# A change to a kernel

A Trainium2 kernel in Tile. Each change is traced through the code before it is run; then its result is given, and at the end why.

## The inputs

From the reference program:

~~~python
D_MODEL = 1024
BATCH = 1
SEQ = 2048
DEPTH = 1
MIX_WIDTH = D_MODEL
SSD_WIDTH = MIX_WIDTH // 2
SSD_HEADDIM = 64
SSD_HEADS = SSD_WIDTH // SSD_HEADDIM
SSD_GROUPS = 2
SSD_STATE = 128
SSD_CONV = 5
SSD_CHUNK = 128
RWKV_WIDTH = MIX_WIDTH - SSD_WIDTH
RWKV_HEADSIZE = 64
RWKV_HEADS = RWKV_WIDTH // RWKV_HEADSIZE
DECAY_LORA = 64
ICLR_LORA = 64
GATE_LORA = 128
D_FF = 4 * D_MODEL
ALPHA = float((2 * DEPTH) ** 0.25)
BETA = float((8 * DEPTH) ** -0.25)
LN_EPS = 1e-5
RMS_EPS = 1e-5
GN_EPS = 64e-5
SSD_XBC = SSD_WIDTH + 2 * SSD_GROUPS * SSD_STATE
SSD_COLS = SSD_WIDTH + SSD_XBC + 2 * SSD_HEADS
RWKV_COLS = 3 * RWKV_WIDTH + DECAY_LORA + ICLR_LORA + GATE_LORA
IN_COLS = SSD_COLS + RWKV_COLS
kernel_name = "hymba_ssd_rwkv7_deepnorm_encoder"
_first_inputs = setup_inputs
_narrow_inputs = setup_inputs
~~~

The reference program's inputs, by name, type and shape:

~~~text
x: float32 [1, 2048, 1024]
ln0_g: float32 [1024]
ln0_b: float32 [1024]
w_in: float32 [1, 1024, 3344]
conv_w: float32 [1, 5, 1024]
conv_b: float32 [1, 1024]
dt_bias: float32 [1, 2, 8]
a_log: float32 [1, 2, 8]
d_skip: float32 [1, 8]
ssd_norm_g: float32 [1, 512]
mu_rwkv: float32 [1, 1792]
w0: float32 [1, 2, 512]
w_up: float32 [1, 2, 64, 512]
a0: float32 [1, 2, 512]
a_up: float32 [1, 2, 64, 512]
g_up: float32 [1, 128, 512]
k_k: float32 [1, 512]
k_a: float32 [1, 512]
r_k: float32 [1, 8, 64]
lnx_g: float32 [1, 512]
lnx_b: float32 [1, 512]
w_out: float32 [1, 1024, 1024]
ln1_g: float32 [1, 1024]
ln1_b: float32 [1, 1024]
w_fc: float32 [1, 1024, 4096]
w_proj: float32 [1, 4096, 1024]
ln2_g: float32 [1, 1024]
ln2_b: float32 [1, 1024]
~~~

## The kernel

This version passes the check below. Parts that the changes do not touch are left out, as marked.

~~~python
from contextlib import ExitStack
import numpy as np
import concourse.bass as bass
import concourse.tile as tile
from concourse import mybir
from concourse._compat import with_exitstack
F32 = mybir.dt.float32
F32R = mybir.dt.float32r
AF = mybir.ActivationFunctionType
ALU = mybir.AluOpType
PSUM = bass.MemoryType.PSUM
DRAM = bass.MemoryType.DRAM
P = 128
T = 2048
D = 1024
NT = T // P
KC = D // P
NB = T // 512
DFF = 4096
UN = T // P
ALPHA = float(2 ** 0.25)
LN_EPS = 1e-5
RMS_EPS = 1e-5
GN_EPS = 64e-5
KAPPA = float(np.exp(np.float64(-0.5)))
_PP = {}
_n = 0
for _name, _w in (("convw", 40), ("convb", 8), ("mu", 14), ("w0", 8), ("a0", 8), ("k_k", 4), ("k_a", 4),
                  ("r_k", 4), ("lnx_g", 4), ("lnx_b", 4), ("ng", 4), ("dskip", 4)):
    _PP[_name] = _n
    _n += _w
NPP = _n
C_ID, C_MU, C_ML, C_MLX, C_ONE, C_BLK, C_HSEL, C_N = 0, 128, 256, 384, 512, 640, 768, 770
R_CEN, R_LMASK, R_OFF, R_HALF, R_I32, R_IDQ, R_N = 0, 128, 256, 320, 322, 354, 482
def _consts():
    c = np.zeros((P, C_N), np.float32)
    r = np.zeros((P, R_N), np.float32)
    i = np.arange(P)
    c[:, C_ID:C_ID + P] = np.eye(P)
    c[:, C_MU:C_MU + P] = i[:, None] <= i[None, :]
    c[:, C_ML:C_ML + P] = i[:, None] >= i[None, :]
    c[:, C_MLX:C_MLX + P] = i[:, None] < i[None, :]
    c[:, C_ONE:C_ONE + P] = 1.0
    same = (i[:, None] // 64) == (i[None, :] // 64)
    c[:, C_BLK:C_BLK + P] = same
    c[:, C_HSEL] = i < 64
    c[:, C_HSEL + 1] = i >= 64
    r[:, R_CEN:R_CEN + P] = np.eye(P) - same / 64.0
    s, t = i % 64, np.arange(64)
    r[:, R_LMASK:R_LMASK + 64] = s[:, None] < t[None, :]
    r[:, R_LMASK + 64:R_LMASK + 128] = s[:, None] <= t[None, :]
    r[:, R_OFF:R_OFF + 64] = (s[:, None] // 32 == t[None, :] // 32) & (s[:, None] % 32 < 16) & (t[None, :] % 32 >= 16)
    r[:, R_HALF:R_HALF + 2] = (i[:, None] // 16) % 2 == np.arange(2)[None, :]
    r[:, R_I32:R_I32 + 32] = i[:, None] % 32 == np.arange(32)[None, :]
    q = np.zeros((2, 64, 8, 16), np.float32)
    for s in range(16):
        q[s % 2, :, s // 2, s] = 1.0
    r[:, R_IDQ:R_IDQ + P] = q.reshape(P, P)
    return c, r
def _pack(a):
    pp = np.zeros((P, NPP), np.float32)
    def put(name, cols):
        pp[:, _PP[name]:_PP[name] + cols.shape[1]] = cols
    ch = lambda v: np.asarray(v).reshape(-1, P).T
    put("convw", np.asarray(a["conv_w"][0]).T.reshape(8, P, 5).transpose(1, 0, 2).reshape(P, 40))
    put("convb", ch(a["conv_b"][0]))
    put("mu", ch(a["mu_rwkv"][0]))
    put("w0", ch(a["w0"][0]))
    put("a0", ch(a["a0"][0]))
    for n in ("k_k", "k_a", "r_k", "lnx_g", "lnx_b"):
        put(n, ch(np.asarray(a[n][0]).reshape(-1)))
    put("ng", ch(a["ssd_norm_g"][0]))
    put("dskip", ch(np.repeat(np.asarray(a["d_skip"][0]), 64)))
    return pp
DMS = (1, 1, 1, 1)
DCS = (1, 1, 0, 1, 1, 0)
PN = 3
PCN = 1
PYN = 1
PGN = 2
PH = 0.3
ML = 0.5
IL = 0.0
KP = 0
DP = 0
PS = 0
IH = 0.4
RORD = (0, 4, 1, 5, 8, 2, 9, 6, 3, 7, 10, 11)
G0 = 2
EVB = {'u': 2, 'sg': 2, 'acc': 2, 'o': 4, 'ld': 3}
XB = 5
NS = 1
ES = 0
SS = 0
R0 = 1.0
R1 = 1.0
R2 = 1.0
OG = 1
FA = 19
FL = 0.4
FH = 1.0
CA = 1
TA = 1
L0 = 0
P0 = 0
HL = 2
CUTS = ([3, 6, 9, 12], [3, 6, 9, 12], [3, 6, 9, 12], [3, 6, 9, 12])
FB = 1
DM2 = (1, 1, 1, 0)
DC2 = (1, 1, 0, 1, 1, 0)
U2 = 17
FE = 1
B_G = 3
B_2 = 2
LR = 0.5
LD = 2
NZ = 2
PC = 0
PM = 0
PI = 0
PP_ = 0
RATE = 4.0
SR = 48.0
NU = 4
AH = 3
MG = 1
class K:
    pass
def setup(k, ctx, tc, I, out, dbg):
    nc = tc.nc
    k.tc, k.nc, k.I, k.out, k.dbg = tc, nc, I, out, dbg
    k.cp = ctx.enter_context(tc.tile_pool(name="consts", bufs=1))
    k.dr = ctx.enter_context(tc.tile_pool(name="scratch", bufs=1, space=DRAM))
    k.cst = k.cp.tile([P, C_N], F32, name="cst")
    nc.sync.dma_start(k.cst, I["consts"])
    k.pp = k.cp.tile([P, NPP], F32, name="pp")
    nc.sync.dma_start(k.pp, I["pp"])
    k.ident = k.cst[:, C_ID:C_ID + P]
    k.eps = k.cp.tile([P, 3], F32, name="eps")
    for j, e in enumerate((LN_EPS, 4.0 * RMS_EPS, GN_EPS)):
        nc.vector.memset(k.eps[:, j:j + 1], e)
    k.mu1 = k.cp.tile([P, 14], F32, name="mu1")
    k.muh = k.cp.tile([P, 14], F32, name="muh")
    mu = k.pp[:, _PP["mu"]:_PP["mu"] + 14]
    nc.vector.tensor_scalar(k.mu1, mu, -1.0, 1.0, ALU.mult, ALU.add)
    nc.vector.tensor_scalar(k.muh, mu, 0.5, None, ALU.mult)
    for name, w in (("convw", 48), ("w0", 16)):
        part = k.pp[:, _PP[name]:_PP[name] + w]
        nc.vector.tensor_scalar(part, part, 0.5, None, ALU.mult)
    k.kah = k.cp.tile([P, 4], F32, name="kah")
    nc.vector.tensor_scalar(k.kah, k.pp[:, _PP["k_a"]:_PP["k_a"] + 4], 0.5, None, ALU.mult)
    k.ka1 = k.cp.tile([P, 4], F32, name="ka1")
    nc.vector.tensor_scalar(k.ka1, k.kah, -1.0, 1.0, ALU.mult, ALU.add)
    k.kkh = k.cp.tile([P, 4], F32, name="kkh")
    nc.vector.tensor_scalar(k.kkh, k.pp[:, _PP["k_k"]:_PP["k_k"] + 4], 0.5, None, ALU.mult)
    k.dtraw = k.cp.tile([P, NT, 16], F32, name="dtraw")
    halo = k.cp.tile([P, 22, 4], F32, name="halo")
    k.halo = {kd: halo[:, j] for j, kd in enumerate([("conv", i) for i in range(8)] + [("rw", i) for i in range(14)])}
    k.hD = [k.dr.tile([P, D], F32, name=f"hD{i}") for i in range(NT)]
    k.xg = [k.dr.tile([4, P, T], F32, name=f"xg{g}") for g in range(2)]
    k.zg = [k.dr.tile([2, P, T], F32, name=f"zg{g}") for g in range(2)]
    k.ysD = [k.dr.tile([2, P, T], F32, name=f"ysD{g}") for g in range(2)]
    k.rk = [k.dr.tile([6, P, T], F32, name=f"rk{g}") for g in range(2)]
    k.bkD = [[k.dr.tile([4, P, T], F32, name=f"bk{g}{d}") for d in range(2)] for g in range(2)]
    k.loD = [k.dr.tile([P, T], F32, name=f"loD{i}") for i in range(2)]
    k.aD = [[k.dr.tile([2, P, T], F32, name=f"aD{g}{d}") for d in range(2)] for g in range(2)]
    k.eD = [[k.dr.tile([2, P, UN * 257], F32, name=f"eD{g}{d}") for d in range(2)] for g in range(2)]
    k.pend = k.cp.tile([P, 2, 2, 2, UN, 2], F32, name="pend")
    k.bD = [k.dr.tile([2, P, T], F32, name=f"bD{g}") for g in range(2)]
    k.gD = [k.dr.tile([2, P, T], F32, name=f"gD{g}") for g in range(2)]
    k.yaD = [k.dr.tile([4, P, T], F32, name=f"yaD{g}") for g in range(2)]
    k.sst = k.cp.tile([P, 2, NT], F32, name="sst")
    k.yS = [k.dr.tile([2, P, T], F32, name=f"yS{g}") for g in range(2)]
    k.yR = [k.dr.tile([2, P, T], F32, name=f"yR{g}") for g in range(2)]
    k.yD = [y[g][i] for y in (k.yS, k.yR) for g in range(2) for i in range(2)]
def ppc(k, name, j):
    c = _PP[name] + j
    return k.pp[:, c:c + 1]
def row_bcast(ap, n):
    return ap.rearrange("(o n) -> o n", o=1).broadcast_to([P, n])
def ln_stats(k, pool, x, eps):
    nc = k.nc
    st = pool.tile([P, 2, 6], F32, name="ln_st")
    for h in range(2):
        nc.vector.bn_stats(st[:, h], x[:, 512 * h:512 * h + 512])
    mv = pool.tile([P, 2], F32, name="ln_mv")
    nc.vector.bn_aggr(mv, st)
    sd = pool.tile([P, 1], F32, name="ln_sd")
    nc.scalar.activation(sd, mv[:, 1:2], AF.Sqrt, bias=eps)
    rs = pool.tile([P, 1], F32, name="ln_rs")
    nc.vector.reciprocal(rs, sd)
    return mv[:, 0:1], rs
def transpose_split(k, src, hi, lo, tok, eng=None):
    nc = k.nc
    for q in range(2):
        pt = k.bank(4, P)
        for j in range(4):
            c = 4 * q + j
            nc.tensor.transpose(pt[:, j], src[:, c * P:(c + 1) * P], k.ident)
        nc.scalar.copy(hi[:, 4 * q:4 * q + 4, tok:tok + P], pt)
        (eng or nc.vector).tensor_tensor(lo[:, 4 * q:4 * q + 4, tok:tok + P], pt, hi[:, 4 * q:4 * q + 4, tok:tok + P], ALU.subtract)
BASE = {"rw": 1552, "dt": 1536, "conv": 512, "z": 0}
class Projection:
    def __init__(self, k, wp, ev):
        self.k, self.wp, self.ev = k, wp, ev
    def weights(self, kind, i):
        k, nc, wp = self.k, self.k.nc, self.wp
        col = BASE[kind] + P * i
        wh = wp.tile([P, KC, P], F32R, name="wh")
        wl = wp.tile([P, KC, P], F32R, name="wl")
        for q in range(2):
            cs = slice(4 * q, 4 * q + 4)
            w = self.tile("ld")[:, :512].rearrange("p (c m) -> p c m", c=4)
            nc.sync.dma_start(w, k.I["w_in"][512 * q:512 * q + 512, col:col + P].rearrange("(c p) m -> p c m", p=P))
            nc.scalar.copy(wh[:, cs], w)
            nc.gpsimd.tensor_tensor(wl[:, cs], w, wh[:, cs], ALU.subtract)
        return wh, wl
    def matmuls(self, w, hh, hl):
        k, nc = self.k, self.k.nc
        wh, wl = w
        pt = k.psg.tile([P, 512], F32, name=k.psg_name)
        for c in range(KC):
            nc.tensor.matmul(pt, wh[:, c], hh[:, c], start=(c == 0), stop=False)
            nc.tensor.matmul(pt, wl[:, c], hh[:, c], start=False, stop=False)
            nc.tensor.matmul(pt, wh[:, c], hl[:, c], start=False, stop=(c == KC - 1))
            if c % 2:
                yield pt
    def tile(self, name):
        return self.ev.tile([P, 518], F32, name=name, bufs=EVB[name])
    def halo(self, kind, i, n, pt, left, right):
        k, nc = self.k, self.k.nc
        u = self.tile("u")
        edge = k.halo[kind, i]
        if n == 0:
            nc.vector.memset(u[:, 0:left], 0.0)
        else:
            nc.vector.tensor_copy(u[:, 0:left], edge[:, 0:left])
        if n == NB - 1:
            nc.vector.memset(u[:, left + 512:left + 512 + right], 0.0)
        nc.scalar.copy(u[:, left:left + 512], pt)
        if n < NB - 1:
            nc.vector.tensor_copy(edge[:, 0:left], u[:, 512:512 + left])
        return u
    def store(self, dst, n, lag, o):
        lo = 512 * n - lag
        hi = T if n == NB - 1 else 512 * n + 512 - lag
        s = max(0, -lo)
        self.k.nc.sync.dma_start(dst[:, max(lo, 0):hi], o[:, s:hi - lo])
    def evac(self, kind, i, n, pt):
        k, nc, tile, store = self.k, self.k.nc, self.tile, self.store
        if kind == "dt":
            u = tile("u")
            nc.scalar.copy(u[:, :512], pt)
            yield
            tp = k.bank(4, P)
            for j in range(4):
                nc.tensor.transpose(tp[:, j], u[:, j * P:(j + 1) * P], k.ident)
            nc.vector.tensor_copy(k.dtraw[:, 4 * n:4 * n + 4], tp[:, :, 0:16])
            return
        if kind == "z":
            s = tile("sg")
            nc.scalar.activation(s[:, :512], pt, AF.Tanh, scale=0.5)
            o = tile("o")
            nc.vector.scalar_tensor_tensor(o[:, :512], s[:, :512], 1.0, pt, ALU.add, ALU.mult)
            nc.sync.dma_start(k.zg[i // 2][i % 2, :, 512 * n:512 * n + 512], o[:, :512])
            return
        if kind == "conv":
            u = self.halo(kind, i, n, pt, 4, 2)
            N = 514 if n == NB - 1 else 512
            a = tile("acc")
            cw = _PP["convw"] + 5 * i
            nc.scalar.activation(a[:, :N], u[:, 0:N], AF.Identity, scale=k.pp[:, cw:cw + 1], bias=ppc(k, "convb", i))
            for j in range(1, 5):
                nc.vector.scalar_tensor_tensor(a[:, :N], u[:, j:j + N], k.pp[:, cw + j:cw + j + 1], a[:, :N], ALU.mult, ALU.add)
            s = tile("sg")
            nc.scalar.activation(s[:, :N], a[:, :N], AF.Tanh)
            o = tile("o")
            nc.vector.scalar_tensor_tensor(o[:, :N], s[:, :N], 1.0, a[:, :N], ALU.add, ALU.mult)
            g, j = (i // 2, i % 2) if i < 4 else (i % 2, i // 2)
            store(k.xg[g][j], n, 2, o)
            return
        q, p = i // 4, i % 4
        g, pr = p // 2, p % 2
        N = 513 if n == NB - 1 else 512
        lo = max(512 * n - 1, 0)
        c0, c1 = lo - 512 * n + 1, N
        def window(src):
            t = tile("ld")
            if c0:
                nc.gpsimd.memset(t[:, 0:c0], 0.0)
            nc.sync.dma_start(t[:, c0:c1], src[:, lo:lo + c1 - c0])
            return t
# ... lines 293 to 308 left out
            nc.scalar.activation(o[0:64, :N], o[0:64, :N], AF.Tanh)
        elif i == 13:
            nc.scalar.activation(o[:, :N], o[:, :N], AF.Tanh, scale=0.5)
            nc.gpsimd.tensor_scalar(o[:, :N], o[:, :N], 0.5, 0.5, ALU.mult, ALU.add)
        if i >= 12:
            store(k.loD[i - 12], n, 1, o)
            return
        dst = k.rk[g]
        if q != 1:
            store(dst[2 + q + pr], n, 1, o)
            if q == 2:
                b = tile("o")
                nc.gpsimd.tensor_tensor(b[:, :N], bon[:, :N], o[:, :N], ALU.mult)
                store(k.bD[g][pr], n, 1, b)
            return
        sq = tile("sg")
        nc.scalar.activation(sq[:, :N], o[:, :N], AF.Square, scale=ppc(k, "k_k", p))
        yield
        blocks = [(c, min(c + P, N)) for c in range(0, N, P)]
        st = k.bank(5, 2)
        for j, (b0, b1) in enumerate(blocks):
            nc.tensor.matmul(st[0:b1 - b0, j], sq[:, b0:b1], k.cst[:, C_HSEL:C_HSEL + 2], start=True, stop=True)
        ds = self.ev.tile([P, 5, 2], F32, name="ds")
        dx = tile("sg")[:, :512].rearrange("p (j h x) -> p j h x", j=4, h=2)
        kkd = tile("o")
        for j0, j1, w in ((0, 4, P), (4, len(blocks), 1)):
            if j0 == j1:
                continue
            rows = ds[0:w, j0:j1]
            nc.vector.tensor_scalar(rows, st[0:w, j0:j1], 1e-24, None, ALU.max)
            nc.vector.reciprocal(rows, rows)
            nc.scalar.copy(dx[0:w, 0:j1 - j0], rows.unsqueeze(3).broadcast_to([w, j1 - j0, 2, 64]))
            yield
            rb = k.bank(512)
            for j in range(j0, j1):
                c = (j - j0) * P
                nc.tensor.transpose(rb[:, c:c + w], dx[0:w, j - j0], k.ident[0:w, 0:w])
            W = (j1 - j0 - 1) * P + w
            cs = slice(P * j0, P * j0 + W)
            nc.vector.scalar_tensor_tensor(kkd[:, cs], o[:, cs], ppc(k, "k_k", p), rb[:, 0:W], ALU.mult, ALU.mult)
        store(dst[pr], n, 1, kkd)
        ks = []
        kh = tile("u")
        nc.scalar.activation(kh[:, :N], o[:, :N], AF.Copy, scale=k.kkh[:, p:p + 1])
        for d, av in enumerate(avs):
            bo = tile("o")
            nc.vector.scalar_tensor_tensor(bo[:, :N], av[:, :N], 1.0, kh[:, :N], ALU.add, ALU.mult)
            store(k.bkD[g][d][pr], n, 1, bo)
            kd = tile("acc")
            nc.scalar.activation(kd[:, :N], av[:, :N], AF.Identity, scale=k.kah[:, p:p + 1], bias=k.ka1[:, p:p + 1])
            nc.gpsimd.tensor_tensor(kd[:, :N], kd[:, :N], o[:, :N], ALU.mult)
            store(k.bkD[g][d][2 + pr], n, 1, kd)
            ks.append(kd)
        rw = window(dst[2 + pr])
        trk = tile("sg")
        nc.vector.tensor_tensor(trk[:, :N], ks[0][:, :N], ks[1][:, :N], ALU.add)
        nc.vector.scalar_tensor_tensor(trk[:, :N], rw[:, :N], ppc(k, "r_k", p), trk[:, :N], ALU.mult, ALU.mult)
        yield
        bo = tile("o")
        for a0, a1 in ((0, 512), (512, N)):
            if a0 < a1:
                bp = k.bank(512)
                nc.tensor.matmul(bp[:, :a1 - a0], k.cst[:, C_BLK:C_BLK + P], trk[:, a0:a1], start=True, stop=True)
                nc.scalar.copy(bo[:, a0:a1], bp[:, :a1 - a0])
        store(k.bD[g][pr], n, 1, bo)
def lora(k, lp, ev):
    nc, I = k.nc, k.I
    scan = lp.tile([P, 4, P], F32, name="scan")
    nc.gpsimd.memset(scan, 1.0)
    nc.gpsimd.memset(scan[:, :, 0:1], 0.0)
    scan = scan.rearrange("p u t -> p (u t)")
    def lora_weights(nm):
        raw = lp.tile([P, 4, 257], F32, name="et", bufs=2).rearrange("p u t -> p (u t)")[:, 0:1024].rearrange("p (d c) -> p d c", d=2)
        for q in range(2):
            nc.sync.dma_start(raw[64 * q:64 * q + 64], I[nm].rearrange("d r c -> r d c"))
        uh = lp.tile([P, 2, 512], F32R, name="uph")
        nc.scalar.copy(uh, raw)
        ul = lp.tile([P, 2, 512], F32R, name="upl")
        nc.vector.tensor_tensor(ul, raw, uh, ALU.subtract)
        return uh, ul
    def block(q, n, p, d, uh, ul, xr, bias):
        pt = k.pss.tile([P, 512], F32, name="ps")
        nc.tensor.matmul(pt, uh[:, d, P * p:P * p + P], xr, start=True, stop=False)
        nc.tensor.matmul(pt, ul[:, d, P * p:P * p + P], xr, start=False, stop=True)
        o = lp.tile([P, 512], F32, name="lo", bufs=2)
        nc.scalar.activation(o, pt, AF.Tanh, bias=ppc(k, bias, 4 * d + p), scale=0.5)
        g, pr = p // 2, p % 2
        if q:
            nc.sync.dma_start(k.aD[g][d][pr, :, 512 * n:512 * n + 512], o)
            return
        nc.gpsimd.tensor_scalar(o, o, 0.5, 0.5, ALU.mult, ALU.add)
        yield
        s0 = 4 * n if d == 0 else UN - 4 - 4 * n
        Ps = ev.tile([P, 518], F32, name="acc")[:, :512].rearrange("p (u t) -> p u t", u=4)
        nc.vector.tensor_tensor_scan(Ps.rearrange("p u t -> p (u t)"), scan, o if d == 0 else o[:, ::-1], 0.0, ALU.mult, ALU.add)
        Pm = lp.tile([P, 516], F32, name="pm", bufs=2).rearrange("p (u t) -> p u t", u=4)
        mid = Ps[:, :, 63:64]
        nc.gpsimd.tensor_tensor(Pm[:, :, 1:129], Ps, mid.broadcast_to([P, 4, P]), ALU.subtract)
        nc.vector.tensor_scalar(Pm[:, :, 0:1], mid, -1.0, None, ALU.mult)
        yield
        nc.vector.tensor_copy(k.pend[:, g, d, pr, s0:s0 + 4], Pm[:, :, 0:129:128])
        et = lp.tile([P, 4, 257], F32, name="et", bufs=2)
        nc.scalar.activation(et[:, :, 0:129], Pm, AF.Exp, scale=-KAPPA)
        nc.scalar.activation(et[:, :, 129:257], Pm[:, :, 1:129], AF.Exp, scale=KAPPA)
        nc.sync.dma_start(k.eD[g][d][pr, :, 257 * s0:257 * s0 + 1028], et.rearrange("p u t -> p (u t)"))
    held = []
    for q, (nm, bias) in enumerate((("w_up", "w0"), ("a_up", "a0"))):
        uh, ul = lora_weights(nm)
        def inputs(q, n):
            xf = lp.tile([P, 512], F32, name="lxf")
            for r in range(2):
                nc.sync.dma_start(xf[64 * r:64 * r + 64], k.loD[0][64 * q:64 * q + 64, 512 * n:512 * n + 512])
            return xf
        xf = inputs(q, 0)
        for n in range(NB):
            xr = lp.tile([P, 512], F32R, name="lxr")
            nc.scalar.copy(xr, xf)
            nc.vector.tensor_tensor(xr[64:P], xf[64:P], xr[64:P], ALU.subtract)
            if n + 1 < NB:
                xf = inputs(q, n + 1)
            for p in range(4):
                for d in range(2):
                    held.append(block(q, n, p, d, uh, ul, xr, bias))
                    for b in list(held):
                        if next(b, END) is END:
                            held.remove(b)
                    yield
    for b in held:
        for _ in b:
            pass
        yield
def phase_in(k):
    nc, tc, I = k.nc, k.tc, k.I
    with ExitStack() as ctx:
        hp = ctx.enter_context(tc.tile_pool(name="hT", bufs=1))
        wp = ctx.enter_context(tc.tile_pool(name="win", bufs=2))
        ev = ctx.enter_context(tc.tile_pool(name="evac", bufs=2))
        hh = [hp.tile([P, KC, 512], F32R, name=f"hh{n}") for n in range(NB)]
        hl = [hp.tile([P, KC, 512], F32R, name=f"hl{n}") for n in range(NB)]
        pj = Projection(k, wp, ev)
        def ln0(lp, g, b, t):
            x = lp.tile([P, D], F32, name="x", bufs=XB)
            nc.sync.dma_start(x, I["x"][t * P:(t + 1) * P, :])
            ln_apply(k, lp, x, [g], [b], k.eps[:, 0:1], (L0 >> t % 2) & 1)
            nc.sync.dma_start(k.hD[t], x)
            n = t // 4
            transpose_split(k, x, hh[n], hl[n], (t % 4) * P, nc.gpsimd if (P0 >> t % 2) & 1 else None)
        def project(tiles):
            ws, held = None, iter(())
            for j, (kd, i) in enumerate(tiles):
                w = ws or pj.weights(kd, i)
                ws = pj.weights(*tiles[j + 1]) if j + 1 < len(tiles) else None
                for n in range(NB):
                    for pt in pj.matmuls(w, hh[n], hl[n]):
                        next(held, None)
                        yield
                    for _ in held:
                        pass
                    held = pj.evac(kd, i, n, pt)
                    next(held, None)
            for _ in held:
                pass
        first = [("rw", 12), ("dt", 0), ("conv", 0)][:G0]
        early = [("conv", i) for i in (0, 1, 4, 6, 2, 3, 5, 7)[G0 - 2:]] + [("z", i) for i in range(NZ)]
        rest = [("z", i) for i in range(NZ, 4)] + [("rw", 13)] + [("rw", i) for i in RORD]
        with tc.tile_pool(name="ln0", bufs=2, side="right") as lp, tc.tile_pool(name="ln0c", bufs=1, side="right") as lc:
            g = lc.tile([P, D], F32, name="g0")
            b = lc.tile([P, D], F32, name="b0")
            ws = [pj.weights(*t) for t in first]
            nc.sync.dma_start(g, row_bcast(I["ln0_g"], D))
            nc.sync.dma_start(b, row_bcast(I["ln0_b"], D))
            for n in range(NB):
                for t in range(4 * n, 4 * n + 4):
                    ln0(lp, g, b, t)
                for (kd, i), w in zip(first, ws):
                    for pt in pj.matmuls(w, hh[n], hl[n]):
                        pass
                    for _ in pj.evac(kd, i, n, pt):
                        pass
        with tc.tile_pool(name="lora", bufs=1, side="right") as lp:
            lo = lora(k, lp, ev)
            credit = 0.0
            for _ in project(early):
                credit += LR
                while credit >= 1:
                    credit -= 1
                    next(lo, None)
            for _ in lo:
                pass
        k.ssd = ssd_pieces(k)
        credit = 0.0
        edge = True
        for _ in project(rest):
            credit += RATE
            while credit >= 1:
                credit -= 1
                edge = next(k.ssd, True)
        while not edge:
            edge = next(k.ssd, True)
def ssd_pieces(k):
    nc, tc, I = k.nc, k.tc, k.I
    cp_ctx = tc.tile_pool(name="ssd_c", bufs=1, side="right")
    cp = cp_ctx.__enter__()
    def bank(*shape):
        return k.pss.tile([P, *shape], F32, name="ps")
    def small(name):
        return cp.tile([P, NT, 16], F32, name=name)
    def vec(name, src):
        t = cp.tile([P, 16], F32, name=name)
        nc.sync.dma_start(t, row_bcast(src.rearrange("d h -> (d h)"), 16))
        return t
    bias, na = vec("dtb", I["dt_bias"]), vec("na", I["a_log"])
    nc.scalar.activation(na, na, AF.Exp)
    nc.vector.tensor_scalar(na, na, -1.0, None, ALU.mult)
    bc = lambda ap: ap.unsqueeze(1).broadcast_to([P, NT, 16])
    x, e, s, s2, q = (small(n) for n in ("xd0", "xd1", "xdt0", "xdt1", "t0"))
    nc.vector.tensor_tensor(x, k.dtraw, bc(bias), ALU.add)
    nc.vector.tensor_scalar(e, x, -1.0, None, ALU.mult)
    nc.vector.tensor_tensor(e, x, e, ALU.max)
    nc.scalar.activation(e, e, AF.Exp, scale=-1.0)
    nc.vector.tensor_scalar(s, e, 2.0, None, ALU.add)
    nc.vector.reciprocal(s, s)
    nc.vector.tensor_tensor(s, s, e, ALU.mult)
    nc.vector.tensor_tensor(s2, s, s, ALU.mult)
    nc.vector.tensor_scalar(q, s2, 1.0 / 13, None, ALU.mult)
    for j in (11, 9, 7, 5, 3):
        nc.vector.scalar_tensor_tensor(q, q, 1.0 / j, s2, ALU.add, ALU.mult)
    nc.vector.scalar_tensor_tensor(q, q, 1.0, s, ALU.add, ALU.mult)
    nc.vector.tensor_scalar(x, x, 0.0, None, ALU.max)
    dt = k.dtraw
    nc.vector.scalar_tensor_tensor(dt, q, 2.0, x, ALU.mult, ALU.add)
    da = small("xd0")
    nc.vector.tensor_tensor(da, dt, bc(na), ALU.mult)
    yield
    pa, pb, pc = (bank(NT, 16) for _ in range(3))
    nc.tensor.matmul(pa, k.cst[:, C_MU:C_MU + P], da, start=True, stop=True)
    nc.tensor.matmul(pb, k.cst[:, C_MLX:C_MLX + P], da, start=True, stop=True)
    nc.tensor.matmul(pc, k.cst[:, C_ONE:C_ONE + P], da, start=True, stop=True)
    xc, cf, dtot = (small(n) for n in ("xc", "cf", "dtot"))
    tot, e1, e2 = (small(n) for n in ("xd1", "xdt0", "xdt1"))
    nc.vector.tensor_copy(xc[:, :, 0:8], pa[:, :, 0:8])
    nc.vector.tensor_copy(xc[:, :, 8:16], pb[:, :, 8:16])
    nc.vector.tensor_copy(tot, pc)
    nc.scalar.activation(dtot, tot, AF.Exp)
    nc.vector.tensor_tensor(tot, tot, xc, ALU.subtract)
    nc.scalar.activation(e1, xc, AF.Exp)
    nc.scalar.activation(e2, tot, AF.Exp)
    fr = small("t0")
    for h, (u, v) in enumerate(((e2, e1), (e1, e2))):
        hs = slice(8 * h, 8 * h + 8)
        nc.vector.tensor_tensor(cf[:, :, hs], u[:, :, hs], dt[:, :, hs], ALU.mult)
        nc.vector.tensor_copy(fr[:, :, hs], v[:, :, hs])
    yield
    rows, frows = (k.dr.tile([2 * P, P], F32, name=n) for n in ("rows", "frows"))
    for src, dst in ((xc, rows), (fr, frows)):
        for hf in range(2):
            tp = bank(P)
            nc.tensor.transpose(tp, src[:, 8 * hf:8 * hf + 8, :], k.ident)
            rt = cp.tile([P, P], F32, name=f"sm{hf}")
            nc.scalar.copy(rt, tp)
            nc.sync.dma_start(dst[hf * P:(hf + 1) * P, :], rt)
    yield
    h4 = lambda ap: ap.rearrange("p (h x) -> p h x", h=4)
    hb = lambda ap: ap.unsqueeze(2).broadcast_to([P, 4, 64])
    chan = lambda ap: ap.rearrange("a p t -> p a t")
    S, held = {}, {}
    def load(g, d, s):
        c = s if d == 0 else NT - 1 - s
        j0 = 16 * c + 8 * d + 4 * g
        xs = cp.tile([P, 4, P], F32, name=f"xs{d}", bufs=2 if d == 0 else 1)
        nc.sync.dma_start(xs, chan(k.xg[g][:, :, P * c:P * c + P]))
        R = cp.tile([P, 4, P], F32, name=f"R{d}")
        nc.sync.dma_start(R, rows[j0:j0 + 4, :].unsqueeze(0).broadcast_to([P, 4, P]))
        held[d] = g, s, xs, R
    def visit(g, d, s):
        c = s if d == 0 else NT - 1 - s
        tok = slice(P * c, P * c + P)
        j0 = 8 * d + 4 * g
        col = slice(j0, j0 + 4)
        if d not in held:
            load(g, d, s)
            yield
        assert held[d][:2] == (g, s)
        xs, R = held[d][2:]
        if s >= NT // 2:
            yo = cp.tile([P, 2, P], F32, name=f"yo{d}")
            nc.sync.dma_start(yo, chan(k.ysD[g][:, :, tok]))
            z = cp.tile([P, 2, P], F32, name=f"zt{d}")
            nc.sync.dma_start(z, chan(k.zg[g][:, :, tok]))
        tr = bank(4, P)
        for i in range(3):
            nc.tensor.transpose(tr[:, i], xs[:, i], k.ident)
        sc = tr[:, 3]
        nc.tensor.matmul(sc, xs[:, 2], xs[:, 3], start=True, stop=True)
        E = R
        for h in range(4):
            nc.vector.tensor_scalar(E[:, h], E[:, h], xc[:, c, j0 + h:j0 + h + 1], 0.0, ALU.subtract, ALU.min if d == 0 else ALU.max)
        yield
        nc.scalar.activation(E, E, AF.Exp, scale=1.0 if d == 0 else -1.0)
        xtok = tr[:, 0:2].rearrange("p a x -> p (a x)")
        xdt = cp.tile([P, 256], F32, name=f"xdt{d}")
        nc.vector.tensor_tensor(h4(xdt), h4(xtok), hb(dt[:, c, col]), ALU.mult)
        if s < NT - 1:
            xd = cp.tile([P, 256], F32, name=f"xd{d}")
            nc.vector.tensor_tensor(h4(xd), h4(xtok), hb(cf[:, c, col]), ALU.mult)
            bt = cp.tile([P, P], F32, name=f"bt{d}")
            nc.scalar.copy(bt, tr[:, 2])
        yield
        sm = cp.tile([P, P], F32, name=f"sm{d}")
        m = k.cst[:, C_MU:C_MU + P] if d == 0 else k.cst[:, C_ML:C_ML + P]
        nc.vector.tensor_tensor(sm, sc, m, ALU.mult)
        F = cp.tile([P, 2, P], F32, name=f"F{d}")
        for hh in range(2):
            r0 = 16 * c + j0 + hh
            nc.sync.dma_start(F[64 * hh:64 * hh + 64], frows[r0:r0 + 3:2, :].unsqueeze(0).broadcast_to([64, 2, P]))
        yield
        (nc.vector if ES > d else nc.gpsimd).tensor_tensor(E, E, sm.unsqueeze(1).broadcast_to([P, 4, P]), ALU.mult)
        off, so = None, bank(4, P)
        if s:
            off = so[:, 0:2]
            for i in range(2):
                nc.tensor.matmul(off[:, i], S[d][:, P * i:P * i + P], xs[:, 3], start=True, stop=True)
        if s < NT - 1:
            sp = so[:, 2:4].rearrange("p a x -> p (a x)")
            nc.tensor.matmul(sp, bt, xd, start=True, stop=True)
        yield
        yp = bank(2, P)
        for h in range(4):
            nc.tensor.matmul(yp[64 * (h % 2):64 * (h % 2) + 64, h // 2], xdt[:, 64 * h:64 * h + 64], E[:, h], start=True, stop=True)
        if s == 0:
            S[d] = cp.tile([P, 256], F32, name=f"S{d}")
# ... lines 640 to 649 left out
        t = cp.tile([P, 2, P], F32, name=f"t{d}")
# ... lines 651 to 687 left out
DENSE, HELD, LAST, END = "dense", "held", "last", object()
def out_pieces(k):
    nc, tc, I = k.nc, k.tc, k.I
    with ExitStack() as ctx:
        cp = ctx.enter_context(tc.tile_pool(name="part_c", bufs=1, side="right"))
        wk = ctx.enter_context(tc.tile_pool(name="part_w", bufs=2, side="right"))
        def weights(c0):
            wh, wl = [cp.tile([P, 4, D], F32R, name=n) for n in ("woh", "wol")]
            def raw(i):
                w = wk.tile([P, 4, P], F32, name="yr").rearrange("p a t -> p (a t)")
                r = (c0 + i // 2) * P
                nc.sync.dma_start(w, I["w_out"][r:r + P, 512 * (i % 2):512 * (i % 2) + 512])
                return w
# ... lines 701 to 710 left out
        def load(t, ys, first):
            h = wk.tile([P, D], F32, name="h")
            nc.sync.dma_start(h, k.hD[t])
            yr = wk.tile([P, 4, P], F32, name="yr")
            for g in range(2):
                nc.sync.dma_start(yr[:, 2 * g:2 * g + 2], ys[g][:, :, P * t:P * t + P].rearrange("a p t -> p a t"))
            if first:
                rsb = wk.tile([P, 2, P], F32, name="rsb")
# ... lines 719 to 721 left out
            yh = wk.tile([P, 4, P], F32R, name="yh")
            nc.scalar.copy(yh, yr)
            yl = wk.tile([P, 4, P], F32R, name="yl")
            nc.gpsimd.tensor_tensor(yl, yr, yh, ALU.subtract)
            return t, h, yh, yl
        def products(ops, first, rows=None):
            (wh, wl), (t, h, yh, yl) = k.wo, ops
            for hf in range(2):
                hs = slice(512 * hf, 512 * hf + 512)
                pt = k.psg.tile([P, 512], F32, name=k.psg_name)
# ... lines 732 to 745 left out
        def gates(blocks):
            raw = wk.tile([P, D], F32, name="h")
            nc.sync.dma_start(raw[:, :512], I["g_up"])
            gh, gl = (cp.tile([P, 512], F32R, name=n) for n in ("gh", "gl"))
            nc.scalar.copy(gh, raw[:, :512])
            nc.vector.tensor_tensor(gl, raw[:, :512], gh, ALU.subtract)
            def inputs(n):
                x = wk.tile([P, 4, P], F32, name="yr")
                nc.sync.dma_start(x.rearrange("p a t -> p (a t)"), k.loD[1][:, 512 * n:512 * n + 512])
                xh = wk.tile([P, 4, P], F32R, name="yh")
                nc.scalar.copy(xh, x)
                xl = wk.tile([P, 4, P], F32R, name="yl")
                nc.gpsimd.tensor_tensor(xl, x, xh, ALU.subtract)
                return xh, xl
            ops = inputs(blocks[0])
            for n in blocks:
                nxt = inputs(blocks[1]) if n == blocks[0] else None
                xh, xl = (x.rearrange("p a t -> p (a t)") for x in ops)
                for g in range(2):
                    o = wk.tile([P, D], F32, name="h")
                    for pr in range(2):
                        cs = slice(P * (2 * g + pr), P * (2 * g + pr) + P)
                        pt = k.psg.tile([P, 512], F32, name=k.psg_name)
# ... lines 769 to 780 left out
        rt = wk.tile([2 * NT, P], F32, name="rt", bufs=1)
        nc.scalar.copy(rt, tp[0:2 * NT])
        rsD = k.dr.tile([2, NT, P], F32, name="rsD")
# ... lines 784 to 800 left out
        for n, parts in (("ln1_g", (("gh", 512), ("gl", 512))), ("ln1_b", (("b1", 512), ("rsb", 256), ("rsb", 256)))):
            row, c = [], 0
            for tag, w in parts:
                r = (wk if tag == "rsb" else cp).tile([P, w], F32, name=tag)
# ... lines 805 to 826 left out
def phase_rwkv(k):
    nc, tc, I = k.nc, k.tc, k.I
    with ExitStack() as ctx:
        lg = ctx.enter_context(tc.tile_pool(name="rw_lg", bufs=NU))
        ld = ctx.enter_context(tc.tile_pool(name="rw_ld", bufs=LD))
        cp = ctx.enter_context(tc.tile_pool(name="rw_c", bufs=1))
        wk = ctx.enter_context(tc.tile_pool(name="rw_wk", bufs=1))
        sm = ctx.enter_context(tc.tile_pool(name="rw_sm", bufs=2))
        rc = cp.tile([P, R_N], F32, name="rc")
        nc.sync.dma_start(rc, I["rconsts"])
        idq = rc[:, R_IDQ:R_IDQ + P].rearrange("p (m t) -> p m t", m=8)
        NM = [cp.tile([P, 2, 2, 2, 64], F32, name=f"nm{i}") for i in range(NU)]
        for t in NM:
            nc.gpsimd.memset(t, 0.0)
        dtab = cp.tile([P, 8, UN], F32, name="dtab")
# ... lines 842 to 845 left out
        CH, k.ch = k.psc.tile([P, 2, 2, 2, 64], F32, name="ch"), 0
# ... lines 847 to 849 left out
        KR, RA, BKT, ZV, AT, AD, NI, ZZ, FIN = {}, {}, {}, {}, {}, {}, {}, {}, {}
        def dram(ap, offset, *dims):
            return bass.AP(tensor=ap.tensor, offset=ap.offset + offset, ap=[list(d) for d in dims])
        def c2(ap):
            return ap.rearrange("p (c t) -> p c t", c=2)
        def pairs(ap):
            return ap.rearrange("a p t -> p a t")
        def windows(E, pr):
            ap = E[:, pr]
            return bass.AP(tensor=ap.tensor, offset=ap.offset, ap=[list(ap.ap[0]), [64, 2], [1, 2], [1, 64]])
        KE = nc.gpsimd if KP else nc.vector
        DE = nc.gpsimd.tensor_copy if DP else nc.scalar.copy
        def prep(u):
            pg, s = u % 2, u // 2
            kr = KR[u] = lg.tile([P, 2, 2, 2, 3, 64], F32, name="kr")
            ra = RA[u] = lg.tile([P, 2, 2, 2, 2, 64], F32, name="ra")
            bkt = BKT[u] = lg.tile([P, 2, 2, 2, 2, 64], F32, name="bkt")
            zv = ZV[u] = lg.tile([P, 2, 2, 2, 2, 64], F32, name="zv")
            at = AT[u] = sm.tile([P, 2, 2, 2, 64], F32, name="at", bufs=AH - MG + 1)
# ... lines 869 to 871 left out
            for d in range(2):
# ... lines 873 to 875 left out
                rk = ld.tile([P, 6, P], F32, name="rk")
                nc.sync.dma_start(rk, pairs(k.rk[pg][:, :, tok]))
                bk0 = ld.tile([P, 4, P], F32, name="bk0")
                nc.sync.dma_start(bk0, pairs(k.bkD[pg][d][:, :, tok]))
                E = ld.tile([P, 2, 257], F32, name="E")
# ... lines 881 to 883 left out
                bk = wk.tile([P, 2, 2, 3, 64], F32, name="bk", bufs=2)
# ... lines 885 to 892 left out
                gps = [k.ps.tile([P, 2, 2, 2, 64], F32, name="ps") for h in range(2)]
# ... lines 894 to 905 left out
                tps = [k.ps.tile([P, 2, 2, 64], F32, name="ps") for h in range(2)]
# ... lines 907 to 914 left out
                if d:
                    vs = wk.tile([P, 2, P], F32, name="vrev")
                    nc.scalar.copy(vs, rk[:, 4:6, ::-1])
                tp = k.ps.tile([P, 2, P], F32, name="ps")
# ... lines 919 to 924 left out
            ad = AD[u] = k.dr.tile([64 * 1040], F32, name="ad", bufs=4)
            for h in range(2):
                nc.sync.dma_start(dram(ad, 33280 * h, [64, 64], [4160, 8], [1, 64]), at[hsl(h)].rearrange("p d r c t -> p (d r c) t"))
        def inverse(u):
            la = sm.tile([P, 16, 16], F32, name="la")
            for q in range(2):
                nc.sync.dma_start(la[64 * q:64 * q + 64], dram(AD[u], 0, [1040, 64], [64, 16], [1, 16]))
            ln = sm.tile([P, 8, 16], F32, name="ln")
            eng = nc.gpsimd
            eng.tensor_copy(ln, idq)
            tmp = sm.tile([P, 40], F32, name="ltmp")
# ... lines 936 to 941 left out
            nd = k.dr.tile([64, 8, 2, 16], F32, name="nd", bufs=4)
            for q in range(2):
                nc.sync.dma_start(nd[:, :, q], ln[64 * q:64 * q + 64])
            ni = NI[u] = sm.tile([P, 8, 16], F32, name="ni")
            for h in range(2):
                nc.sync.dma_start(ni[hsl(h)], dram(nd, 8192 * h, [16, 64], [1024, 8], [1, 16]))
        def dense(ins, n):
            k.credit += n * (R0 if k.u < 1 else R1 if k.u < 18 else R2)
            with tc.issue_after(ins.ins):
                while k.credit >= 1:
                    p = next(k.fill, END) if next(k.ssd, END) is END else END
                    if p is END or p is HELD:
                        k.credit = min(k.credit, 1.0)
                        return
                    k.credit -= p is DENSE
        def merge(u):
# ... lines 958 to 960 left out
            ao = sm.tile([P, 8, 64], F32, name="ao", bufs=1)
            nc.vector.tensor_tensor(ao, ats, rc[:, R_OFF:R_OFF + 64].unsqueeze(1).broadcast_to([P, 8, 64]), ALU.mult)
            dd = sm.tile([P, 8, 2, 16], F32, name="dd", bufs=1)
# ... lines 964 to 966 left out
            n0 = sm.tile([P, 8, 32], F32, name="n0", bufs=1)
            nc.vector.transpose(n0, dd)
            ip = k.psi.tile([P, 2, 8, 32], F32, name="ip")
# ... lines 970 to 975 left out
            t1 = sm.tile([P, 8, 32], F32, name="t1", bufs=1)
# ... lines 977 to 982 left out
            n0 = sm.tile([P, 8, 32], F32, name="n0", bufs=1)
# ... lines 984 to 987 left out
            ip = k.psi.tile([P, 2, 8, 32], F32, name="ip")
# ... lines 989 to 995 left out
            t1 = sm.tile([P, 8, 32], F32, name="t1", bufs=1)
# ... lines 997 to 1005 left out
        def chain(u):
# ... lines 1007 to 1009 left out
            if s == 0:
                ZZ[pg] = sm.tile([P, 2, 2, 64], F32, name=f"zz{pg}")
                nc.gpsimd.memset(ZZ[pg], 0.0)
            pairs_of = [(pr, d, h) for pr in range(2) for d in range(2) for h in range(2)]
            def product(lhs, rhs):
                k.ch ^= 1
                out = CH[:, k.ch]
                for pr, d, h in pairs_of:
                    mm = nc.tensor.matmul(out[hsl(h), d, pr], lhs(d, pr, h), rhs(d, pr, h), start=True, stop=True)
                return out, mm
            yp = k.psy.tile([P, 2, 2, 2, 64], F32, name="yp")
            for c in range(2):
                yield
                rp, mm = product(lambda d, pr, h: kr[:, d, pr, c, 2 * h], lambda d, pr, h: zv[:, d, pr, c, h])
                rs = sm.tile([P, 2, 2, 64], F32, name="rs")
# ... lines 1025 to 1037 left out
                if not (last and c):
                    zp, mm = product(lambda d, pr, h: bkt[:, d, pr, c, h], lambda d, pr, h: zv[:, d, pr, c, h])
                    zz = ZZ[pg]
                    zn = ZZ[pg] = sm.tile([P, 2, 2, 64], F32, name=f"zz{pg}")
# ... lines 1042 to 1045 left out
                    else:
                        zt = sm.tile([P, 2, 2, 64], F32, name="zt")
# ... lines 1048 to 1061 left out
            for d in range(2):
# ... lines 1063 to 1066 left out
                ya = sm.tile([P, 2, P], F32, name="ye")
# ... lines 1068 to 1071 left out
        def finish(u):
            pg, fin = u % 2, FIN.pop(u)
            fin = [(nat, sm.tile([P, 2, P], F32, name="ya")) for nat in fin]
            for nat, ya in fin:
                yo = sm.tile([P, 4, P], F32, name="yo")
# ... lines 1077 to 1080 left out
            for nat, ya in fin:
                cp_ = k.ps.tile([P, 2, P], F32, name="ps")
                nc.tensor.matmul(cp_, rc[:, R_CEN:R_CEN + P], ya, start=True, stop=True)
                (nc.scalar.copy if CA else nc.vector.tensor_copy)(ya, cp_)
                sq = wk.tile([P, 2, P], F32, name="sq")
                nc.scalar.activation(sq, cp_, AF.Square)
                yield
                vp = k.ps.tile([P, 2, P], F32, name="ps")
                nc.tensor.matmul(vp, k.cst[:, C_BLK:C_BLK + P], sq, start=True, stop=True)
                yield
                sd = sm.tile([P, 2, P], F32, name="sd")
# ... lines 1092 to 1095 left out
            for (nat, ya), sd in zip(fin, sds):
                tok = slice(P * nat, P * nat + P)
                bon = wk.tile([P, 2, P], F32, name="bon2")
                nc.sync.dma_start(bon, pairs(k.bD[pg][:, :, tok]))
                gate = wk.tile([P, 2, P], F32, name="gate")
# ... lines 1101 to 1111 left out
                o = wk.tile([P, 2, P], F32, name="o")
# ... lines 1113 to 1115 left out
        def step(g, pri):
            if pri:
                with tc.high_priority(offset=pri):
                    return next(g, END)
            return next(g, END)
# ... lines 1121 to 1137 left out
        U = 2 * UN
# ... lines 1139 to 1157 left out
def ln_apply(k, pool, x, g, b, eps, spread=False):
    nc = k.nc
    mean, rs = ln_stats(k, pool, x, eps)
    if spread:
        sh = pool.tile([P, 1], F32, name="ln_sh")
# ... lines 1163 to 1175 left out
def load_rows(k, pool, names):
    out = []
    for n in names:
        t = pool.tile([P, D], F32, name="row_" + n[-1])
        k.nc.sync.dma_start(t, row_bcast(k.I[n], D))
        out.append([t])
    return out
ORDER = (1, 6, 7, 5, 2, 4, 3)
DOWN = (1, 6, 7, 5, 2, 3, 4)
def sums_a(eng, a, new):
    for i in (5, 6, 3):
        a[i] = new(i)
    eng.tensor_tensor(a[5], a[7], a[4], ALU.add)
    eng.tensor_tensor(a[6], a[5], a[1], ALU.subtract)
    eng.tensor_tensor(a[7], a[1], a[7], ALU.subtract)
    eng.tensor_tensor(a[3], a[2], a[6], ALU.subtract)
def sums_b(eng, b, new):
    for i in (5, 6, 4):
        b[i] = new(i)
    eng.tensor_tensor(b[5], b[7], b[1], ALU.subtract)
    eng.tensor_tensor(b[6], b[3], b[5], ALU.subtract)
    eng.tensor_tensor(b[7], b[3], b[7], ALU.subtract)
    eng.tensor_tensor(b[4], b[6], b[2], ALU.subtract)
def phase_mlp(k):
    nc, tc, I = k.nc, k.tc, k.I
    blocks = [list(range(4, 12)), [0, 1, 2, 3, 12, 13, 14, 15]]
    NP = DFF // P // 2
    NG = NP // 2
    uD = [[k.dr.tile([P, 7, 2, 512], F32, name=f"uD{b}_{g}") for g in range(NG)] for b in range(2)]
    pD = [k.dr.tile([P, 7, 2, 512], F32, name=f"pD{g}") for g in range(NG)]
    hD = {i: k.dr.tile([P, 4, 512], F32, name=f"hT{i}") for i in ORDER}
    def split(hi, lo, x):
        nc.scalar.copy(hi, x)
        nc.vector.tensor_tensor(lo, x, hi, ALU.subtract)
    with ExitStack() as ctx:
        xp = ctx.enter_context(tc.tile_pool(name="mlp_x", bufs=1, reuse_waits="tile"))
        hh, hl = {}, {}
        for i in range(1, 8):
            xp.tile([P, 512], F32, name=f"sc{i}")
        def scratch(i):
            return xp.tile([P, 512], F32, name=f"sc{i}")
        def hprep(b, i):
            s = {}
            for t, slots in ((blocks[b][i], (1, 2)), (blocks[b][4 + i], (7, 3))):
                h = xp.tile([P, D], F32, name="h", bufs=2)
# ... lines 1221 to 1236 left out
        def operand(j):
            hh[j] = xp.tile([P, 4, 512], F32R, name=f"hh{j}")
            hl[j] = xp.tile([P, 4, 512], F32R, name=f"hl{j}")
        ahead = {}
        def hahead():
            ahead[1] = [xp.tile([P, D], F32, name="h", bufs=2) for _ in range(2)]
            ahead[6] = [scratch(i) for i in (1, 2, 3, 4)]
            for j, parts in ahead.items():
                n = 4 // len(parts)
                for m, x in enumerate(parts):
                    nc.sync.dma_start(x.rearrange("p (c t) -> p c t", c=n), hD[j][:, n * m:n * m + n])
        def hload(j):
            operand(j)
            if j in ahead:
                n = 4 // len(ahead[j])
                for m, x in enumerate(ahead[j]):
                    split(hh[j][:, n * m:n * m + n], hl[j][:, n * m:n * m + n], x.rearrange("p (c t) -> p c t", c=n))
                return
            lo = hl[j].bitcast(F32)
            nc.sync.dma_start(lo, hD[j])
            nc.scalar.copy(hh[j], lo)
            (nc.gpsimd if j in (5, 4) else nc.vector).tensor_tensor(hl[j], lo, hh[j], ALU.subtract)
# ... lines 1259 to 1265 left out
        def wtile(i):
            return wp.tile([P, 512], F32, name=f"wa{i}")
        def wraw(q, new=wtile):
            a = {}
            for i, hf, f in ((1, 0, 0), (7, 0, 1), (4, 1, 1), (2, 1, 0)):
                a[i] = new(i)
                c0 = P * (2 * q + f)
                nc.sync.dma_start(a[i].rearrange("p (c m) -> p c m", c=4),
                                  I["w_fc"][512 * hf:512 * hf + 512, c0:c0 + P].rearrange("(c p) m -> p c m", p=P))
            sums_a(nc.gpsimd, a, new)
            return a
# ... lines 1277 to 1279 left out
        wp = ctx.enter_context(tc.tile_pool(name="mlp_w", bufs=1, reuse_waits="tile"))
        def wsplit(a, i):
            hi, lo = (wp.tile([P, 4, P], F32R, name=f"{n}{i}") for n in ("wh", "wl"))
            split(hi, lo, a[i].rearrange("p (c m) -> p c m", c=4))
            return hi, lo
        def pprep(g, r):
            s = {}
            for i, f, hf in ((1, 0, 0), (7, 0, 1), (2, 1, 0), (3, 1, 1)):
                s[i] = scratch(i)
                r0 = P * (4 * g + 2 * r + f)
                nc.sync.dma_start(s[i], I["w_proj"][r0:r0 + P, 512 * hf:512 * hf + 512])
            sums_b(nc.gpsimd, s, scratch)
            for i in ORDER:
                nc.sync.dma_start(pD[g][:, i - 1, r], s[i])
        def up(b, q, w, after, between):
            u, c = {}, {}
            def post(i, pt):
                if i == 1:
                    u["x"] = wp.tile([P, 512], F32, name="ux")
                    nc.scalar.copy(u["x"], pt)
                elif i == 6:
                    u["1"] = wp.tile([P, 512], F32, name="u1")
                    nc.vector.tensor_tensor(u["1"], u["x"], pt, ALU.add)
                elif i == 7:
                    u["2"] = wp.tile([P, 512], F32, name="u2")
                    nc.vector.tensor_tensor(u["2"], u["1"], pt, ALU.add)
                else:
                    s, x, op = {2: (1, None, None), 3: (7, "1", ALU.add), 4: (2, "2", ALU.subtract), 5: (4, "2", ALU.add)}[i]
                    a = c[s] = wp.tile([P, 512], F32, name=f"ua{s}")
# ... lines 1309 to 1315 left out
            for i in ORDER:
                if i in (2, 3):
                    pt = banks[1 if i == 2 else 5]
                else:
                    pt = banks[i] = k.ps.tile([P, 512], F32, name="ps")
# ... lines 1321 to 1327 left out
            sums_a(nc.vector, c, lambda i: wp.tile([P, 512], F32, name=f"ua{i}"))
# ... lines 1329 to 1336 left out
            def after(i):
                if a:
                    nw[i] = wsplit(a, i)
            def between(i):
                if b == 0 and q == NP - 1:
                    hload(i)
# ... lines 1343 to 1351 left out
    with ExitStack() as ctx:
        wk = ctx.enter_context(tc.tile_pool(name="mlp_d", bufs=4, reuse_waits="tile"))
        ap_ = ctx.enter_context(tc.tile_pool(name="mlp_acc", bufs=1, reuse_waits="tile"))
        steps = [(b, i, g) for b in range(2) for i in DOWN for g in range(NG)]
        def load(b, i, g):
            out = []
            for src, eng, names in ((uD[b][g], nc.vector, ("uh", "ul")), (pD[g], nc.gpsimd, ("ph", "pl"))):
                hi, lo = (wk.tile([P, 2, 512], F32R, name=n) for n in names)
                x = lo.bitcast(F32)
                nc.sync.dma_start(x, src[:, i - 1])
                nc.scalar.copy(hi, x)
                eng.tensor_tensor(lo, x, hi, ALU.subtract)
                out += [hi, lo]
            return out
# ... lines 1366 to 1368 left out
        def residual(b):
            for t in blocks[b]:
                y[t] = ap_.tile([P, D], F32, name="y", bufs=NT)
                nc.sync.dma_start(y[t], k.hD[t])
                nc.scalar.mul(y[t], y[t], ALPHA)
        def take(b, i, j, pt):
            t1, t2 = blocks[b][j], blocks[b][4 + j]
            add = lambda eng, t, c, x, op=ALU.add: eng.tensor_tensor(y[t][:, c * 512:c * 512 + 512], y[t][:, c * 512:c * 512 + 512], x, op)
            if i == 1:
                u[j] = ap_.tile([P, 512], F32, name=f"u{j}")
# ... lines 1379 to 1398 left out
        def finish(t, spread):
            ln_apply(k, wk, y[t], *rows, k.eps[:, 0:1], spread)
            nc.sync.dma_start(k.out[t * P:(t + 1) * P, :], y[t])
        for n, (b, i, g) in enumerate(steps):
# ... lines 1403 to 1408 left out
            if g == 0:
                banks = [k.ps.tile([P, 512], F32, name="ps") if j < 3 else k.bank(512) for j in range(4)]
# ... lines 1411 to 1417 left out
def body(ctx, tc, I, out, dbg=None, upto=99):
    k = K()
    setup(k, ctx, tc, I, out, dbg)
    def pool(name, bufs):
        return c1.enter_context(tc.tile_pool(name=name, bufs=bufs, space=PSUM))
    def use(p, name):
        k.bank = lambda *shape: p.tile([P, *shape], F32, name=name)
# ... lines 1425 to 1452 left out
def kernel_body(ctx: ExitStack, tc: tile.TileContext, ins, out):
    body(ctx, tc, ins, out)
_INS = ["x", "ln0_g", "ln0_b", "w_in", "dt_bias", "a_log", "w_up", "a_up", "g_up", "w_out",
        "ln1_g", "ln1_b", "w_fc", "w_proj", "ln2_g", "ln2_b"]
def kernel(**inputs):
# ... lines 1458 to 1467 left out
    for name, a in host.items():
        a = np.ascontiguousarray(a)
        arrays[f"in_{name}_dram"] = a
        aps[name] = nc.dram_tensor(f"in_{name}_dram", a.shape, mybir.dt.from_np(a.dtype), kind="ExternalInput").ap()
    out = nc.dram_tensor("out_0_dram", (T, D), F32, kind="ExternalOutput").ap()
# ... lines 1473 to 1477 left out
~~~

## The check

Each version is built for the chip and then run in the instruction-level simulator with its race detector on. The run must end, and the outputs must be finite and agree with the reference within bounds. A version can fail by a data race, a semaphore race, a deadlock, NaN or inf, wrong values, a read of memory that it has not written, or a refusal by the build. The simulator fills memory that was never written with NaN and refuses most reads of bytes that still belong to an earlier tile. Tile gives a tile its slot at its first write; tiles of one tag take their slots in the order in which the code first writes them, while other ready work may be reordered; a deadlock over slots is found when the kernel is built.

## Change 1, to the kernel above

~~~diff
--- before.py
+++ after.py
@@ -119,7 +119,7 @@
 PM = 0
 PI = 0
 PP_ = 0
-RATE = 4.0
+RATE = 3.0
 SR = 48.0
 NU = 4
 AH = 3
@@ -469,8 +469,9 @@
             for _ in held:
                 pass
         first = [("rw", 12), ("dt", 0), ("conv", 0)][:G0]
-        early = [("conv", i) for i in (0, 1, 4, 6, 2, 3, 5, 7)[G0 - 2:]] + [("z", i) for i in range(NZ)]
-        rest = [("z", i) for i in range(NZ, 4)] + [("rw", 13)] + [("rw", i) for i in RORD]
+        early = [t for a, b in zip((0, 1, 4, 6), range(4)) for t in (("conv", a), ("z", b))]
+        rest = [("conv", 2), ("rw", 13), ("conv", 3), ("conv", 5), ("rw", 0), ("conv", 7), ("rw", 1), ("rw", 2)]
+        rest += [("rw", i) for i in RORD if i > 2]
         with tc.tile_pool(name="ln0", bufs=2, side="right") as lp, tc.tile_pool(name="ln0c", bufs=1, side="right") as lc:
             g = lc.tile([P, D], F32, name="g0")
             b = lc.tile([P, D], F32, name="b0")
~~~

### Trace

1. The hunks in order:
   - `RATE = 4.0` becomes `3.0`: SSD pieces drawn per yield of `project(rest)`.
   - `early` becomes conv0, z0, conv1, z1, conv4, z2, conv6, z3.
   - `rest` becomes conv2, rw13, conv3, conv5, rw0, conv7, rw1, rw2, then rw 4, 5, 8, 9, 6, 3, 7, 10, 11. No shape, tag or bank changes; the order of writes to `k.xg`, `k.zg`, `k.rk`, `k.bD` and `k.loD[1]` does.

2. Is every tile projected once? `first` is rw12 and dt. Convs 0, 1, 4, 6 are early and 2, 3, 5, 7 are in `rest`. All four z are early. rw13 and rw 0 to 11 are in `rest`. The set is complete, with 17 tiles in `rest` against 15 before.

3. Does the rw order still feed its windows? For q=1, `rw = window(dst[2 + pr])` needs r of the same p. The order is 0 before 4, 1 before 5, 2 before 6, and 3 before 7. For q=2 the evacuation uses `bon`, whose load is left out; 8 follows 4, 9 follows 5, 10 follows 6, and 11 follows 7. The tail 7, 10 is unchanged: `for _ in held: pass` drains the last evacuation of 7 before `evac` of 10 starts.

4. Does lora lose anything? It reads `k.loD[0]`, stored by rw12 in `first`. `early` now gives 8 × 16 = 128 yields at `LR = 0.5`, hence 64 steps. `for _ in lo: pass` drains the rest before `rest` begins, so the `aD` data exist.

5. Slots of `u`, `acc`, `sg`, `o`: the conv branch of `evac` contains no yield, so one `next(held, None)` finishes it, and conv7 sits between rw0 and rw1, not beside a suspended k evacuation. The halo tiles are keyed by `(kind, i)`, so interleaving kinds does not mix edges. This closes without a clash.

6. Which conv feeds which SSD group? `g, j = (i // 2, i % 2) if i < 4 else (i % 2, i // 2)`. Conv 0, 1, 4, 6 give `xg[0]` parts 0, 1, 2, 3. Conv 2, 3, 5, 7 give `xg[1]` parts 0, 1, 2, 3. Formerly all eight preceded `k.ssd = ssd_pieces(k)`. Now all of `xg[1]` is written while the SSD pieces run.

7. What holds `load(1, d, s)` behind those stores? It reads all four parts with `chan(k.xg[g][:, :, P * c:P * c + P])`. No printed test asks whether they are written; only the piece count separates them. Tile orders a read after writes already traced; a later store can only be ordered after the read.

8. When are the stores traced? `matmuls` yields at c = 1, 3, 5, 7: 4 per block, 16 per tile. Conv7 is the sixth tile. Its n=0 store follows 84 yields, or 252 pieces; its n=3 store follows 96 yields, or 288 pieces. Conv5 ends at 64 yields, or 192 pieces.

9. When does group 1 load? `S[d]` is keyed by d alone and rebuilt at `s == 0`, so a direction finishes one group before the next. Group 0 has 16 × 2 = 32 visits, after three setup yields. For d=1, s=0 the chunk is c=15, columns 1920 to 2047, part of the n=3 stores. The first such load must therefore come after piece 288, which requires about 285 / 32 ≈ 8.9 pieces per visit.

10. How many pieces has a visit? The printed part yields after `load` (only when not in `held`), after the `E` subtraction, after `xdt`, after `F`, and after the `off`/`sp` products: four or five. The tail of `visit`, `weave` and the driver are left out. Two or three more yields would give six to eight, so group 0 would end near pieces 195 to 259. Stepping both directions per yield would make it earlier still. Prefetch through `held` can only advance the load.

11. A middle figure: at seven per visit, group 1 begins near piece 227, yield 76, inside rw0, before conv7 has traced any matmul. `xg[1][3]`, the C operand in `xs[:, 3]`, is then unwritten and feeds `nc.tensor.matmul(sc, xs[:, 2], xs[:, 3], ...)`.

12. Could z cause a similar loss? `zg` is now complete before SSD starts, and `dtraw` comes from `first`. Both close.

13. Weighing: the rw and z orders hold. The risk is the group 1 load overtaking conv7, closed only if a visit spends about nine pieces, which the printed yields do not reach. The forecast is a DMA reading never-written DRAM in `xg[1]`, with NaN following from it. The unseen driver leaves real doubt.

Verdict before the run: it reads memory that it has not written, or goes out of bounds (chance of passing: 39 in 100).

### Result

The version produced NaN or inf.

~~~text
NonfiniteError: xg1_99 has 16384 nan elements, 25%
~~~

## Trying a fix

Steps 7 to 11 found it. The 16384 NaN elements are P × P, one of the four parts that `load` takes from `xg[1]`: 25%, likely conv7's `xg[1][3]`. The repair must hold the SSD pieces back until conv7's stores are traced.

~~~diff
--- before.py
+++ after.py
@@ -498,5 +498,5 @@
                 pass
         k.ssd = ssd_pieces(k)
-        credit = 0.0
+        credit = -192.0
         edge = True
         for _ in project(rest):
~~~

Pieces now start at yield 65, so conv7's n=3 stores are traced after 288 − 192 = 96 pieces. Group 0 has 32 visits of at least four printed yields, about 128 pieces, so group 1 should load later even with a prefetch. Of 816 pieces 624 remain; at nine per visit, 64 visits need about 580. The left-out driver and a possible spill into the next phase are the remaining risks. Chance of passing: 85 in 100.

The patched version passed the check.

The run confirms that holding the pieces back closes the fault in the simulator; the patched version was not run on a chip. Only group 1's loads had to be traced after conv7's stores, not the SSD pieces as a whole; the patch itself starts the pieces before conv7's first store. It cures the order but draws no SSD piece in the first 64 yields, so it also holds back the setup and group 0, whose inputs were already complete. The floor of 128 guesses at the left-out driver: one piece per visit yield. Safety still rests on piece counts; moving group 1's convs into `early` would remove that dependence.

## Why change 1 failed

Tile orders a read only behind writes traced before it, so the load of `xg[1]` needs its store traced first. The rule comes from the code and Tile's tracing. Before the change every conv was in `first` or `early`, drained before `k.ssd = ssd_pieces(k)`. A chip would be harmed too: nothing in the code holds this load behind the store, so it takes whatever the DRAM held (not run).

The trace in hindsight. The forecast of the cause was right; the verdict named the unwritten read as the failure, while the check reported the NaN which that read brought in. Steps 7 to 9 decided it, and 285 / 32 ≈ 8.9 recounts correctly. Step 11 rested on a guess, "At seven per visit, group 1 begins near piece 227"; neither run settles that count. With one whole part missing and conv5's present, a failing load of chunk 0 was traced after piece 156 and no later than piece 252, and one of chunk 15 after piece 192 and no later than piece 288. Both ranges lie above the 96 pieces after which the patched version has traced conv7's last store. Step 10's range rested on the left-out tail of `visit` and on the driver. The failure settles the doubt left in step 13: the load did overtake conv7.

To carry over. When a change moves a producer into the loop that also steps its consumer by a credit rate, compare the piece count at which each store is traced with the one at which the load is traced, because Tile orders a read only behind writes traced before it.
